# Fourth weight sum of the odd MLP units moved from an accumulating DMA to VectorE, and the final mean diagonal moved from VectorE to ScalarE

A Trainium2 kernel in raw Bass, reviewed for correctness before it was run.

## The reference

~~~python
import math
import jax, jax.numpy as jnp
from jax import lax
import numpy as np
D_MODEL = 2048
BATCH = 1
SEQ = 256
DEPTH = 2
CHUNK = 64
N_MIXERS = 2
N_ATTN_LAYERS = (DEPTH + 1) // 2
N_GLA_LAYERS = DEPTH // 2
DIFF_HEAD_DIM = 128
DIFF_HEADS = D_MODEL // (2 * DIFF_HEAD_DIM)
Q_BLOCK = 128
GLA_HEADS = 4
GLA_KEY_DIM = D_MODEL // 2
GLA_VAL_DIM = D_MODEL
GLA_DK = GLA_KEY_DIM // GLA_HEADS
GLA_DV = GLA_VAL_DIM // GLA_HEADS
GLA_GATE_RANK = 16
GLA_GATE_TAU = 16.0
D_FF = 4 * D_MODEL
DN_ALPHA = (2.0 * DEPTH) ** 0.25
DN_BETA = (8.0 * DEPTH) ** -0.25
LN_EPS = 1e-5
RMS_EPS = 1e-6
kernel_name = "hybrid_diffattn_gla_deepnorm_encoder"
def layer_norm(x, g, b):
    xf = x.astype(jnp.float32)
    mu = jnp.mean(xf, axis=-1, keepdims=True)
    xc = xf - mu
    var = jnp.mean(xc * xc, axis=-1, keepdims=True)
    y = xc * lax.rsqrt(var + LN_EPS) * g.astype(jnp.float32) + b.astype(jnp.float32)
    return y.astype(x.dtype)
def rms_norm(x, g):
    xf = x.astype(jnp.float32)
    y = xf * lax.rsqrt(jnp.mean(xf * xf, axis=-1, keepdims=True) + RMS_EPS) * g.astype(jnp.float32)
    return y.astype(x.dtype)
def diff_attention(x, w_qkv, w_o, lam, subln, lam_init):
    B, S, _ = x.shape
    H, d = DIFF_HEADS, DIFF_HEAD_DIM
    qkv = x @ w_qkv
    q, k, v = jnp.split(qkv, [2 * H * d, 4 * H * d], axis=-1)
    q = q.reshape(B, S, H, 2, d) * (d ** -0.5)
    k = k.reshape(B, S, H, 2, d)
    v = v.reshape(B, S, H, 2 * d)
    lamf = lam.astype(jnp.float32)
    lam_full = (jnp.exp(jnp.sum(lamf[0] * lamf[1])) - jnp.exp(jnp.sum(lamf[2] * lamf[3]))
                + lam_init)
    k_chunk = jnp.arange(S) // CHUNK
    def block(i):
        q_blk = lax.dynamic_slice_in_dim(q, i * Q_BLOCK, Q_BLOCK, axis=1)
        s = jnp.einsum('bqhjd,bkhjd->bhjqk', q_blk, k).astype(jnp.float32)
        q_chunk = (i * Q_BLOCK + jnp.arange(Q_BLOCK)) // CHUNK
        allowed = k_chunk[None, :] <= q_chunk[:, None]
        s = jnp.where(allowed, s, -jnp.inf)
        p = jax.nn.softmax(s, axis=-1)
        w = p[:, :, 0] - lam_full * p[:, :, 1]
        return jnp.einsum('bhqk,bkhe->bqhe', w.astype(v.dtype), v)
    o = lax.map(block, jnp.arange(S // Q_BLOCK))
    o = o.transpose(1, 0, 2, 3, 4).reshape(B, S, H, 2 * d)
    o = rms_norm(o, subln) * (1.0 - lam_init)
    return o.reshape(B, S, H * 2 * d) @ w_o
def gla(x, w_in, w_gk2, b_gk, g_norm, w_o):
    B, S, _ = x.shape
    H, dk, dv = GLA_HEADS, GLA_DK, GLA_DV
    nc = S // CHUNK
    proj = x @ w_in
    q, k, v, r, z = jnp.split(
        proj, [GLA_KEY_DIM, 2 * GLA_KEY_DIM, 2 * GLA_KEY_DIM + GLA_VAL_DIM,
               2 * GLA_KEY_DIM + 2 * GLA_VAL_DIM], axis=-1)
    gk = z @ w_gk2 + b_gk
    log_a = jax.nn.log_sigmoid(gk.astype(jnp.float32)) / GLA_GATE_TAU
    def to_chunks(t, dh):
        return t.astype(jnp.float32).reshape(B, nc, CHUNK, H, dh).transpose(1, 0, 3, 2, 4)
    q = to_chunks(q, dk) * (dk ** -0.5)
    k = to_chunks(k, dk)
    v = to_chunks(v, dv)
    b = jnp.cumsum(to_chunks(log_a, dk), axis=3)
    b_last = b[:, :, :, -1:, :]
    q_dec = q * jnp.exp(b)
    k_inv = k * jnp.exp(-b)
    k_st = k * jnp.exp(b_last - b)
    causal = jnp.tril(jnp.ones((CHUNK, CHUNK), dtype=bool))
    attn = jnp.einsum('nbhtd,nbhsd->nbhts', q_dec, k_inv)
    attn = jnp.where(causal, attn, 0.0)
    o_intra = jnp.einsum('nbhts,nbhsv->nbhtv', attn, v)
    def step(state, inp):
        q_c, k_c, v_c, bl_c = inp
        o_c = jnp.einsum('bhtk,bhkv->bhtv', q_c, state)
        state = (jnp.exp(bl_c)[:, :, 0, :, None] * state
                 + jnp.einsum('bhsk,bhsv->bhkv', k_c, v_c))
        return state, o_c
    state0 = jnp.zeros((B, H, dk, dv), jnp.float32)
    _, o_inter = lax.scan(step, state0, (q_dec, k_st, v, b_last))
    o = (o_intra + o_inter).transpose(1, 0, 3, 2, 4).reshape(B, S, H, dv)
    o = rms_norm(o, g_norm).reshape(B, S, GLA_VAL_DIM) * jax.nn.silu(r.astype(jnp.float32))
    return o.astype(x.dtype) @ w_o
def squared_relu_mlp(x, w1, w2):
    return jnp.square(jax.nn.relu(x @ w1)) @ w2
def setup_inputs(seed: int = 0) -> dict:
    key = jax.random.key(seed)
    ks = jax.random.split(key, 20)
    D = D_MODEL
    NA, NG = N_ATTN_LAYERS, N_GLA_LAYERS
    def nrm(k, shape, scale):
        return jax.random.normal(k, shape, jnp.float32) * scale
    x = nrm(ks[0], (BATCH, SEQ, D), 1.0)
    qk_cols = 4 * DIFF_HEADS * DIFF_HEAD_DIM
    v_cols = 2 * DIFF_HEADS * DIFF_HEAD_DIM
    attn_w_qkv = jnp.concatenate(
        [nrm(ks[1], (NA, D, qk_cols), D ** -0.5),
         nrm(ks[2], (NA, D, v_cols), D ** -0.5 * DN_BETA)], axis=-1)
    attn_w_o = nrm(ks[3], (NA, v_cols, D), v_cols ** -0.5 * DN_BETA)
    attn_lambda = nrm(ks[4], (NA, 4, DIFF_HEAD_DIM), 0.1)
    attn_subln = 1.0 + nrm(ks[5], (NA, 2 * DIFF_HEAD_DIM), 0.01)
    gla_w_in = jnp.concatenate(
        [nrm(ks[6], (NG, D, 2 * GLA_KEY_DIM), D ** -0.5),
         nrm(ks[7], (NG, D, GLA_VAL_DIM), D ** -0.5 * DN_BETA),
         nrm(ks[8], (NG, D, GLA_VAL_DIM), D ** -0.5),
         nrm(ks[9], (NG, D, GLA_GATE_RANK), D ** -0.5)], axis=-1)
    gla_w_gk2 = nrm(ks[10], (NG, GLA_GATE_RANK, GLA_KEY_DIM), GLA_GATE_RANK ** -0.5)
    gla_b_gk = nrm(ks[11], (NG, GLA_KEY_DIM), 0.01)
    gla_norm = 1.0 + nrm(ks[12], (NG, GLA_DV), 0.01)
    gla_w_o = nrm(ks[13], (NG, GLA_VAL_DIM, D), GLA_VAL_DIM ** -0.5 * DN_BETA)
    mlp_w1 = nrm(ks[14], (DEPTH, D, D_FF), D ** -0.5 * DN_BETA)
    mlp_w2 = nrm(ks[15], (DEPTH, D_FF, D), D_FF ** -0.5 * DN_BETA)
    ln_g = 1.0 + nrm(ks[16], (DEPTH, 2, D), 0.01)
    ln_b = nrm(ks[17], (DEPTH, 2, D), 0.01)
    return {"x": x,
            "attn_w_qkv": attn_w_qkv, "attn_w_o": attn_w_o,
            "attn_lambda": attn_lambda, "attn_subln": attn_subln,
            "gla_w_in": gla_w_in, "gla_w_gk2": gla_w_gk2, "gla_b_gk": gla_b_gk,
            "gla_norm": gla_norm, "gla_w_o": gla_w_o,
            "mlp_w1": mlp_w1, "mlp_w2": mlp_w2,
            "ln_g": ln_g, "ln_b": ln_b}
def reference(x, attn_w_qkv, attn_w_o, attn_lambda, attn_subln,
              gla_w_in, gla_w_gk2, gla_b_gk, gla_norm, gla_w_o,
              mlp_w1, mlp_w2, ln_g, ln_b):
    h = x
    for i in range(DEPTH):
        j = i // N_MIXERS
        if i % N_MIXERS == 0:
            lam_init = 0.8 - 0.6 * math.exp(-0.3 * i)
            y = diff_attention(h, attn_w_qkv[j], attn_w_o[j], attn_lambda[j],
                               attn_subln[j], lam_init)
        else:
            y = gla(h, gla_w_in[j], gla_w_gk2[j], gla_b_gk[j], gla_norm[j], gla_w_o[j])
        h = layer_norm(DN_ALPHA * h + y, ln_g[i, 0], ln_b[i, 0])
        f = squared_relu_mlp(h, mlp_w1[i], mlp_w2[i])
        h = layer_norm(DN_ALPHA * h + f, ln_g[i, 1], ln_b[i, 1])
    return h
_drawn_inputs = setup_inputs
def setup_inputs(seed=0):
    import zlib
    import numpy as np
    out = dict(_drawn_inputs(seed))
    spreads = {}
    factors = {'attn_subln': 8.0, 'gla_b_gk': 8.0, 'gla_norm': 8.0, 'ln_g': 2.692, 'ln_b': 2.732}
    for name, (base, spread) in spreads.items():
        noise = np.random.default_rng([zlib.crc32(name.encode()), seed]).standard_normal(out[name].shape)
        drawn = base * np.exp(spread * noise) if base else spread * noise
        out[name] = __import__('jax').numpy.asarray(drawn.astype(out[name].dtype))
    for name, factor in factors.items():
        out[name] = (out[name] * factor).astype(out[name].dtype)
    return out
~~~

## The kernel before

This version passed the check below.

Parts that the change does not touch are left out, as marked.

~~~python
import math
from contextlib import ExitStack
import concourse.bass as bass
from concourse import mybir
F32 = mybir.dt.float32
F32R = mybir.dt.float32r
ALU = mybir.AluOpType
ACT = mybir.ActivationFunctionType
P = 128
D = 2048
SEQ = 256
TB = SEQ // P
KT = D // P
COLS = 512
TILES = 4
KPT = KT // TILES
QUARTERS = D // COLS
DEPTH = 2
FF = 4 * D
CHUNKS = FF // D
CHUNK = 64
HEADS = 8
DH = 128
PAIRS = HEADS // 2
LAM_INIT = 0.8 - 0.6 * math.exp(-0.3 * 0)
Q_SCALE = DH ** -0.5
MASKED = -3.0e38
GLA_HEADS = 4
KEY = D // 2
DK = KEY // GLA_HEADS
DKT = DK // P
DV = D // GLA_HEADS
RANK = 16
TAU = 16.0
GLA_Q_SCALE = DK ** -0.5
KEY_STEPS = 1 + 2 * DKT
ALPHA = (2.0 * DEPTH) ** 0.25
LN_EPS = 1e-5
RMS_EPS = 1e-6
HALVES = 8
FGS = 2 * (HALVES - 1)
FG = 3
MLP_STEPS = 2 + FG * FGS + 2
MLP_LOADS = 2 + FGS + 2
G_V = (2, None, None, 13)
G_UNIT = (3, 6)
G_Q = (0, 3, 9, 11)
G_K = (1, 6, 10, 12)
G_WO = 14
LOADED_UNIT = (3, 4)
LOADED_Q = (0, None, 5, 7)
LOADED_K = (1, None, 6, 8)
LOADED_V = (2, None, None, 9)
AHEAD_WO = G_WO - 10
UNIT_UPS = 2 * len(G_UNIT)
OUT_STEPS = QUARTERS + 1
G_MLP = [G_WO + OUT_STEPS, 0]
G_GLA = G_MLP[0] + MLP_STEPS
G_VR = G_GLA + 4
HEAD_TILES = 11
G_GWO = G_VR + HEAD_TILES * GLA_HEADS // 4
G_MLP[1] = G_GWO + OUT_STEPS
AHEAD_GLA = AHEAD_WO + 1 + MLP_STEPS - MLP_LOADS
AHEAD_GWO = AHEAD_GLA + G_GWO - G_VR - 2 * GLA_HEADS
AHEAD_MLP = [AHEAD_WO + 1, AHEAD_GWO + 1]
COLS_MLP = [2 * PAIRS, 2 * PAIRS + 4 * CHUNKS + 4]
COLS_GLA = 2 * PAIRS + 4 * CHUNKS
PRODUCTS = 7
ADDS = PRODUCTS - 1
RES_OUT = 14
RES_GWO = RES_OUT + ADDS * FGS + 8
RES_MLP = [RES_OUT, RES_GWO + RES_OUT]
ROWS_WO = 2
V_COPIES = 4
ROWS_MLP = [ROWS_WO + 2, 0]
ROWS_VR = ROWS_MLP[0] + 2
ROWS_GWO = ROWS_VR
ROWS_MLP[1] = ROWS_GWO + 2
S1, S2, S3, S4 = range(4)
SCORES_AT = ((1, 2), (5, 6), (5, 6), (1, 2))
FIRST_AT = (5, 4, 4, 5)
MIXED_AT = ((3, 7), (7, 4), (7, 4), (3, 7))
WEIGHED_AT = ((6, 7), (1, 2), (1, 2), (5, 6))
TURNED_AT = ((6, 7), (3, 0), (3, 0), (7, 5))
V_ROWS_AT = (None, (0, 3), (2, 1), None)
REST = ((0, 2), (1, 2), (0, 3), (1, 3))
LAST = ((2, 0), (2, 1), (3, 0), (3, 1))
U_WO = 0
U_GWO = 1
FORMED_WO = 0
FORMED_GLA = 4 + 4 * (HALVES - 1)
FORMED_GWO = FORMED_GLA + 4
FORMED = [FORMED_WO + 4, FORMED_GWO + 4]
U_AT = (0, 2, 4, 7)
P_AT = (1, 3, 5, 6, 8, 9, 10)
UP_SLOTS = 2
ADDED = ({0: 1, 1: 2, 2: 3, 4: 4, 6: 5, 5: 6}, {0: 1, 1: 2, 2: 3, 4: 4, 5: 5, 6: 6})
KEPT_BANK = (6, 7)
HEAD_AT = {name: at for at, name in enumerate(("p0", "p1", "p3", "p2", "p5", "p4", "v2", "p6", "v3", "r2", "r3"))}
HEAD_RAW = {"p0": 0, "p1": 0, "p2": 0, "p3": 3, "p4": 1, "p5": 2, "p6": 0, "v2": 3, "v3": 2, "r2": 1, "r3": 0}
FORM_SUM = {S1: 1, S3: 2, S2: 3, S4: 4}
FORM_HI = {S1: 1, S3: 2, S2: 3, S4: 4}
FORM_LO = {S1: 1, S2: 2, S3: 3, S4: 4}
GLA_HI = {S1: 1, S2: 2, S3: 3, S4: 4}
GLA_LO = {S1: 1, S2: 2, S4: 3, S3: 4}
BANK = 4
LN_BANKS = (5, 6, 7)
def build(nc, x, attn_w_qkv, attn_w_o, attn_lambda, attn_subln, gla_w_in, gla_w_gk2, gla_b_gk,
          gla_norm, gla_w_o, mlp_w1, mlp_w2, ln_g, ln_b, out):
    ctx = ExitStack()
    with ctx:
        def sb(name, shape, dt=F32):
            return ctx.enter_context(nc.sbuf_tensor(name, shape, dt))
        def sem(name):
            return ctx.enter_context(nc.semaphore(name))
# ... lines 116 to 120 left out
        X = sb("X", [P, KT, 2, SEQ], F32R)
# ... lines 122 to 135 left out
        F = nc.alloc_sbuf_tensor_at("F", [P, KT, 2, SEQ], F32R, offset=f_at)
        G = nc.alloc_sbuf_tensor_at("G", [P, GLA_HEADS, DKT, 4, SEQ], F32, offset=f_at)
        G_QD, G_D, G_R = range(3)
# ... lines 139 to 230 left out
        ps = ctx.enter_context(nc.psum_tensor("ps", [P, 8, COLS], F32))
# ... lines 232 to 359 left out
        w_qkv = attn_w_qkv[0].rearrange("(t p) n -> p t n", p=P)
        w_o = attn_w_o[0].rearrange("(t p) n -> p t n", p=P)
        w_in = gla_w_in[0].rearrange("(t p) n -> p t n", p=P)
        w_go = gla_w_o[0].rearrange("(t p) n -> p t n", p=P)
        w_1 = [mlp_w1[m].rearrange("(t p) n -> p t n", p=P) for m in range(DEPTH)]
        w_2 = [mlp_w2[m].rearrange("(t p) n -> p t n", p=P) for m in range(DEPTH)]
        x_rows = x[0].rearrange("(t p) n -> p t n", p=P)
        out_rows = out[0].rearrange("(t p) n -> p t n", p=P)
        def blk(t):
            return slice(t * P, (t + 1) * P)
        first_bank = ((LN_BANKS[0], LN_BANKS[1]), (LN_BANKS[2], BANK))
        def place(L, i):
            return (i % TB, i // TB) if L == 0 else (i // QUARTERS, i % QUARTERS)
        def head_slot(h, role):
            return role if h % 2 == 0 else 3 - role
        def first_slot(i):
            return 0 if i % 2 == 0 else 3
        def unit_up_slot(j):
            return (j + 1) % UP_SLOTS
        def unit_up_count(u, j):
            return 16 * (2 * u + j // 2 + 1)
        block = ctx.enter_context(nc.Block())
        @block.sync
        def _(sp):
            def load_group(g, w, col, row=0):
                for j in range(TILES):
                    sp.wait_ge(lo_ready, 4 * g + j - 3)
                    sp.dma_start(raw[:, j], w[:, bass.ds(row + KPT * j, KPT), bass.ds(col, COLS)]
                                 ).then_inc(raw_full[j], 16)
            def load_quarters(g, w, row, q):
                for j, (k, n) in enumerate(((0, 0), (0, 1), (1, 1), (1, 0))):
# ... lines 391 to 441 left out
            load_unit_up(1, 0)
            sp.wait_ge(lo_ready, at + P_AT[3] + 1)
            load_unit(1, 3, 0, 0)
            sp.wait_ge(lo_ready, at + U_AT[3] + 1)
            load_unit_up(1, 1)
            for p, slot, k, n in ((4, 1, 0, 1), (5, 2, 1, 1), (6, 0, 1, 0)):
                sp.wait_ge(lo_ready, at + P_AT[p] + 1)
                load_unit(1, slot, k, n)
            at = 4 * G_UNIT[1]
# ... lines 451 to 454 left out
            for j in range(TILES):
                sp.wait_ge(lo_ready, at + P_AT[3 + j] + 1)
                sp.dma_start(raw[:, j], w_qkv[:, KPT * j:KPT * (j + 1), 2 * COLS:3 * COLS]).then_inc(raw_full[j], 16)
            load_group(G_K[2], w_qkv, D + 2 * COLS)
# ... lines 459 to 465 left out
            def load_up(m, i, j):
                h, e = i // 2 + 1, i % 2
                c = D // 2 * h + COLS * e
                sp.dma_start(up_raw[j % UP_SLOTS][:, :, :], w_1[m][:, KPT * j:KPT * (j + 1), c:c + COLS]
                             ).then_inc(up_full[j % UP_SLOTS], 16)
            def load_down(m, i, slot, k, n):
                t, c = KPT * (2 * (i // 2) + k), COLS * (2 * (i % 2) + n)
                sp.dma_start(raw[:, slot], w_2[m][:, t:t + KPT, c:c + COLS]).then_inc(raw_full[slot], 16)
            def load_mlp(m):
                g0 = G_MLP[m]
# ... lines 476 to 480 left out
                load_down(m, 0, 0, 0, 0)
                load_up(m, 0, 1)
                for slot, k, n in ((1, 0, 1), (2, 1, 1), (3, 1, 0)):
                    sp.wait_ge(lo_ready, 4 * (g0 + 1) + slot + 1)
                    load_down(m, 0, slot, k, n)
                for i in range(FGS):
                    at = 4 * (g0 + 2 + FG * i)
                    plain = i == FGS - 1
                    sp.wait_ge(lo_ready, at + U_AT[0] + 1)
                    load_up(m, i, 2)
                    sp.wait_ge(lo_ready, at + U_AT[1] + 1)
                    load_up(m, i, 3)
                    if not plain:
                        sp.wait_ge(lo_ready, at + U_AT[2] + 1)
                        load_up(m, i + 1, 0)
                    sp.wait_ge(lo_ready, at + P_AT[3] + 1)
                    load_down(m, i + 1, first_slot(i + 1), 0, 0)
                    if not plain:
                        sp.wait_ge(lo_ready, at + U_AT[3] + 1)
                        load_up(m, i + 1, 1)
                    sp.wait_ge(lo_ready, at + P_AT[4] + 1)
                    load_down(m, i + 1, 1, 0, 1)
                    sp.wait_ge(lo_ready, at + P_AT[5] + 1)
                    load_down(m, i + 1, 2, 1, 0 if plain else 1)
                    sp.wait_ge(lo_ready, at + P_AT[6] + 1)
                    load_down(m, i + 1, first_slot(i), 1, 1 if plain else 0)
                at = 4 * (g0 + 2 + FG * FGS)
                for j, (q, k) in enumerate(LAST):
                    sp.wait_ge(lo_ready, at + j + 1)
                    load_down(m, FGS + 1, j, k, q - 2)
            load_mlp(0)
            sp.wait_ge(lo_ready, 4 * (G_MLP[0] + 2 + FG * (FGS - 1)) + U_AT[3] + 1)
            for i in range(P // RANK):
                sp.dma_start(gk2_raw[RANK * i:RANK * (i + 1), :], gla_w_gk2[0]).then_inc(gk2_loaded, 16)
            with sp.Fori(0, 4) as q:
                load_group(q + G_GLA, w_in, COLS * q)
# ... lines 517 to 553 left out
        def _(pool):
# ... lines 555 to 557 left out
            def out_sum(u, w):
                pool.wait_ge(w_summed, 3 * u + 1)
                pool.dma_start(raw[:, 1], w[:, KPT:2 * KPT, 2 * COLS:3 * COLS], accum_op=ALU.add).then_inc(w_added, 16)
            def third_sum(u):
                t, c = KPT * (2 * u + 1), 2 * D + COLS
                pool.wait_ge(v_w_summed, 2 * u + 1)
                pool.dma_start(raw[:, 1], w_qkv[:, t:t + KPT, c + COLS:c + 2 * COLS], accum_op=ALU.add
                               ).then_inc(v_w3_added, 16)
            def fourth_sum(u):
                t, c, a = KPT * (2 * u + 1), 2 * D + COLS, first_slot(u)
                pool.wait_ge(lo_ready, 4 * G_UNIT[u] + P_AT[2] + 1)
                pool.dma_start(raw[:, a], w_qkv[:, t:t + KPT, c:c + COLS], accum_op=ALU.add).then_inc(v_w4_added, 16)
            def weight_sums(m):
                for i in range(FGS):
                    t, c, u = KPT * (2 * (i // 2) + 1), 2 * COLS * (i % 2), FGS * m + i
                    pool.wait_ge(t_summed, 2 * u + 1)
                    pool.dma_start(raw[:, 1], w_2[m][:, t:t + KPT, c + COLS:c + 2 * COLS], accum_op=ALU.add
                                   ).then_inc(t3_added, 16)
                    pool.wait_ge(lo_ready, 4 * (G_MLP[m] + 2 + FG * i) + P_AT[2] + 1)
                    pool.dma_start(raw[:, first_slot(i)], w_2[m][:, t:t + KPT, c:c + COLS], accum_op=ALU.add
                                   ).then_inc(t4_added, 16)
            def scale_residual(L):
                for i in range(TB * QUARTERS):
                    t, q = place(L, i)
                    pool.wait_ge(ln_turned, 8 * L + i + 1)
                    r = res[:, t, q * COLS:(q + 1) * COLS]
                    pool.tensor_scalar(r, r, ALPHA, None, ALU.mult).then_inc(res_scaled, 1)
            def ln_powers(L):
                for t in range(TB):
                    pool.wait_ge(ln_var, 2 * (L - 1) + t + 1)
                    pool.tensor_tensor(ln_rstd[:, t, 1:2], ln_rstd[:, t, 0:1], minus_half[:, 0:1],
                                       ALU.pow).then_inc(ln_pow, 1)
            def rms_power(n, hp):
                pool.wait_ge(ms_ready, n + 1)
                pool.tensor_tensor(rms_rstd[:, hp, 1, :], rms_rstd[:, hp, 0, :], minus_half[:, :],
                                   ALU.pow).then_inc(rms_pow, 1)
# ... lines 594 to 630 left out
            weight_sums(0)
            pool.wait_ge(w_used, 4 * (G_MLP[0] + 2 + FG * (FGS - 1)) + P_AT[5] + 1)
            load_gb(0, 1)
            ln_powers(2)
# ... lines 635 to 658 left out
            def gain_r(h, t):
                pool.wait_ge(r_gated, 2 * h + t + 1)
                pool.tensor_tensor(silu_r[:, t, :], silu_r[:, t, :], gla_gain, ALU.mult).then_inc(r_gained, 1)
            head_sums(0, 3)
            pool.wait_ge(form_lo, FORMED_GLA + 4)
# ... lines 664 to 683 left out
            weight_sums(1)
            pool.wait_ge(w_used, 4 * (G_MLP[1] + 2 + FG * (FGS - 1)) + P_AT[5] + 1)
            load_gb(1, 1)
            ln_powers(4)
# ... lines 688 to 1334 left out
        def _(act):
# ... lines 1336 to 1440 left out
            def unit_hi(u, p):
# ... lines 1442 to 1449 left out
                else:
                    act.wait_ge(v_w4_added, 16 * u + 16)
                act.wait_ge(w_used, 4 * G_UNIT[u] + P_AT[p] - 3)
                act.activation(hi[:, P_AT[p] % 4], raw[:, slot], ACT.Copy
                               ).then_inc(hi_ready, 2 if p == PRODUCTS - 1 else 1)
            def v_form_high(u):
                for i, f in enumerate((S1, S3, S2, S4)):
                    act.wait_ge(v_form_summed, 4 * u + i + 1)
                    act.activation(v_form[u][:, f, :, 0, :], v_whole[u][:, f, :, 1, :], ACT.Copy).then_inc(v_form_hi, 1)
            def keep_v(at, p, bank, scale=1.0):
                act.wait_ge(w_used, 4 * G_UNIT[0] + max(P_AT[p], P_AT[1]) + 1)
                act.activation(v_unit_rows[:, at, :], ps[:, bank, :], ACT.Copy, scale=scale).then_inc(v_kept, 1)
            split_some(1, 3)
            copy_halves(0, 0, 0, qk_half, 1, Q_SCALE)
# ... lines 1464 to 1562 left out
            def ln_window(g, L):
                if L == 4:
                    act.wait_ge(w_used, 4 * g)
                    act.activation(end_ident[:, :], ident[:, :], ACT.Copy).then_inc(end_idents, 1)
                    act.activation(end_minus[:, 0, :], ident[:, :], ACT.Copy, scale=-1.0).then_inc(end_idents, 1)
                    for q in range(QUARTERS - 1):
                        act.wait_ge(end_scaled, q + 1)
# ... lines 1570 to 1585 left out
            def form_hi_of(s, formed):
                act.wait_ge(form_summed, formed + FORM_SUM[s])
                act.activation(forms[:, s, :, 0, :], form_place[s], ACT.Copy).then_inc(form_hi, 1)
            def up_hi(m, i, j):
                g = FG * i + (G_MLP[m] + 2)
                act.wait_ge(up_full[j % UP_SLOTS], 32 * i + (16 * (2 * FGS * m + j // UP_SLOTS + 1 + UNIT_UPS)))
                act.wait_ge(w_used, 4 * g + U_AT[j] - 3)
                act.activation(hi[:, U_AT[j] % 4], up_raw[j % UP_SLOTS][:, :, :], ACT.Copy).then_inc(hi_ready, 1)
            def down_hi(m, i, c, p):
                g, f, u = FG * i + (G_MLP[m] + 2), i + (G_MLP[m] + 2 - AHEAD_MLP[m]), i + FGS * m
                a, d = first_slot(c), first_slot(c + 1)
                slot = (a, a, a, d, 1, 2, a)[p]
                if p in (0, 3, 5):
                    act.wait_ge(raw_full[slot], 16 * f + 16)
                elif p in (1, 2):
                    act.wait_ge(t_summed, 2 * u + p)
                elif p == 4:
                    act.wait_ge(t3_added, 16 * u + 16)
                else:
                    act.wait_ge(t4_added, 16 * u + 16)
                act.wait_ge(w_used, 4 * g + P_AT[p] - 3)
                act.activation(hi[:, P_AT[p] % 4], raw[:, slot], ACT.Copy
                               ).then_inc(hi_ready, 2 if p == PRODUCTS - 1 else 1)
            def right_halves(n, e, par, used, lo_count, formed):
                act.wait_ge(w_used, used)
                if lo_count is not None:
                    act.wait_ge(f_lo, lo_count)
                if formed is not None:
                    act.wait_ge(form_lo, formed)
                for s in range(2):
                    act.activation(hidden[e][:, 2 * s:2 * s + 2, :], ps[:, 4 * par + 2 * s:4 * par + 2 * s + 2, SEQ:],
                                   ACT.Copy).then_inc(half_copied, 1)
            def squared_relu(n, e, k, half, end=False):
                h = hidden[e]
                for s in range(2):
# ... lines 1621 to 1720 left out
            act.wait_ge(gk_act, 2)
            act.activation(gk_tmp, gk_tmp, ACT.Exp, scale=-1.0).then_inc(gk_act, 1)
            act.wait_ge(gk_act, 3)
            act.activation(gk_tmp, gk_tmp, ACT.Ln, bias=1.0).then_inc(gk_act, 1)
# ... lines 1725 to 1729 left out
            odd_chunks = cum.rearrange("p i (b c t) -> p i b c t", b=2, c=2)[:, :, :, 1, :]
            act.activation(q_decays[:, :, :, 1, :], odd_chunks, ACT.Exp, scale=1.0 / TAU).then_inc(decays_ready, 1)
            copy_halves(G_GLA, COLS_GLA, 0, gla_half)
            split_hi(G_GLA + 2, 0, G_GLA + 2 - AHEAD_GLA)
# ... lines 1734 to 1736 left out
            for j in (1, 2):
                split_hi(G_GLA + 2, j, G_GLA + 2 - AHEAD_GLA)
            act.activation(k_decays[:, :, :, 1, :], odd_chunks, ACT.Exp, scale=-1.0 / TAU).then_inc(decays_ready, 1)
            act.activation(k_decays[:, :, :, 0, :], to_last[:, :, 0::2, :], ACT.Exp, scale=1.0 / TAU
                           ).then_inc(decays_ready, 1)
            act.activation(Gf[:, :, G_R, CHUNK:P], to_last[:, :, 1, :], ACT.Exp, scale=1.0 / TAU
                           ).then_inc(decays_ready, 1)
            act.activation(chunk_decay[:, :, :],
                           cum.rearrange("p i (c t) -> p i c t", t=CHUNK)[:, :, 1:3, CHUNK - 1],
                           ACT.Exp, scale=1.0 / TAU).then_inc(decays_ready, 1)
            copy_halves(G_GLA + 1, COLS_GLA + 1, 1, gla_half)
            split_hi(G_GLA + 2, 3, G_GLA + 2 - AHEAD_GLA)
# ... lines 1749 to 1849 left out
                    split_hi(G_GWO, 0, G_GWO - AHEAD_GWO)
                    v_high(h)
                    split_hi(G_GWO, 1, G_GWO - AHEAD_GWO)
                    head_squares(h)
                    split_hi(G_GWO, 2, G_GWO - AHEAD_GWO)
            sigmoid_block(h, 0)
            sigmoid_block(h, 1)
            split_hi(G_GWO, 3, G_GWO - AHEAD_GWO)
            o_hi_gla(h, 0)
            o_hi_gla(h, 1)
            split_all(G_GWO + 1, G_GWO + 1 - AHEAD_GWO)
            seven_hi(G_GWO + 2, G_GWO + 2 - AHEAD_GWO, U_GWO, FORMED_GWO)
            split_all(G_GWO + 4, G_GWO + 3 - AHEAD_GWO)
            ln_window(G_GWO + 4, 3)
            mlp(1, 3)
            act.wait_ge(ln_quarter, 8 * 3 + TB * QUARTERS + 1)
            c = slice(2 * COLS + SEQ, 3 * COLS)
            act.dma_start(out_rows[:, 1, c], res[:, 1, c]).then_inc(out_stored, 16)
        @block.vector
        def _(dve):
            def split_lo(g, j):
                dve.wait_ge(hi_ready, 4 * g + j + 1)
                dve.tensor_tensor(lo[:, j], raw[:, j], hi[:, j].bitcast(F32), ALU.subtract).then_inc(lo_ready, 1)
            def split_some(g, n):
                for j in range(n):
                    split_lo(g, j)
            def split_all(g):
                split_some(g, TILES)
            def x_lo_quarter(L, i):
                t, q = place(L, i)
                dve.wait_ge(x_hi, 8 * L + i + 1)
# ... lines 1881 to 1905 left out
            def softmax_max(n, hp):
# ... lines 1907 to 1924 left out
                dve.wait_ge(maxes, 4 * n + 4)
                dve.tensor_scalar(neg_max[:, :], row_max[:, :], -1.0, None, ALU.mult).then_inc(neg_max_ready, 1)
            def mix_maps(n, hp):
                dve.wait_ge(exps_done, 4 * n + 4)
                dve.reciprocal(inv_sum[:, :], row_sum[:, :]).then_inc(mix, 1)
                dve.wait_ge(mix, 4 * n + 1)
                dve.tensor_scalar(neg_lam_inv[:, :], inv_sum[:, 2:4], neg_lam[:, 0:1], None, ALU.mult).then_inc(mix, 1)
                dve.wait_ge(mix, 4 * n + 2)
                for t, (a, b) in enumerate(((0, P), (P, 384))):
                    dve.tensor_scalar(probs[:, 1, a:b], probs[:, 1, a:b], neg_lam_inv[:, t:t + 1], None,
                                      ALU.mult).then_inc(mix, 1)
                dve.wait_ge(mix, 4 * n + 4)
                if hp:
# ... lines 1938 to 1942 left out
            def normalise(n, hp):
                dve.wait_ge(sq_done, 2 * n + 2)
                dve.tensor_scalar(rms_rstd[:, hp, 0, :], sq_sum[:, hp, :], 1.0 / SEQ, RMS_EPS,
                                  ALU.mult, ALU.add).then_inc(ms_ready, 1)
                dve.wait_ge(rms_pow, n + 1)
                for t in range(TB):
                    dve.scalar_tensor_tensor(out=o_norms[n // 2][:, hp, t, :],
                                             in0=ps[:, WEIGHED_AT[n // 2][hp], t * SEQ:(t + 1) * SEQ],
                                             scalar=rms_rstd[:, hp, 1, t:t + 1], in1=subln,
                                             op0=ALU.mult, op1=ALU.mult).then_inc(o_normed, 1)
            def o_lo_head(n, hp):
                dve.wait_ge(o_hi, n + 1)
                dve.tensor_tensor(F[:, 2 * n:2 * n + 2, 1, :],
                                  ps[:, TURNED_AT[n // 2][hp], :].rearrange("p (e t) -> p e t", e=2),
                                  F[:, 2 * n:2 * n + 2, 0, :].bitcast(F32), ALU.subtract).then_inc(o_lo, 1)
            def add_halves(n, par, dst, scale=None):
                for s in range(2):
                    dve.wait_ge(half_copied, 2 * n + (s + 1))
# ... lines 1961 to 1964 left out
                    else:
                        dve.scalar_tensor_tensor(out=dst[:, 2 * s:2 * s + 2, :], in0=left, scalar=scale, in1=qk_half,
                                                 op0=ALU.mult, op1=ALU.add).then_inc(halves_added, 1)
            def qk_low(n, src, high, dst):
                for s in range(2):
# ... lines 1970 to 1982 left out
            def unit_sum(u, j):
                a = first_slot(u)
                dve.wait_ge(raw_full[j], 16 * LOADED_UNIT[u] + 16)
                dve.wait_ge(lo_ready, 4 * G_UNIT[u] + P_AT[j - 1] + 1)
                dve.tensor_tensor(raw[:, a], raw[:, a], raw[:, j], ALU.add).then_inc(v_w_summed, 1)
            def v_add(u, p, at, bank, op=ALU.add):
                dve.wait_ge(w_used, 4 * G_UNIT[u] + P_AT[p] + 1)
                r = v_unit_rows[:, at, :]
                dve.tensor_tensor(r, r, ps[:, BANK + bank, :], op).then_inc(v_added, 1)
# ... lines 1992 to 2019 left out
            for i in range(2):
                dve.tensor_tensor_reduce(lam_rows[:, 2 * i, :], lam_rows[:, 2 * i, :], lam_rows[:, 2 * i + 1, :],
                                         1.0, 0.0, ALU.mult, ALU.add, lam_parts[:, i:i + 1]).then_inc(lam_dots, 1)
            dve.wait_ge(wz_hi_ready, 1)
            dve.tensor_tensor(wz[:, :, 0, RANK:2 * RANK], wz_raw, wz[:, :, 0, 0:RANK].bitcast(F32), ALU.subtract).then_inc(set_up, 1)
            dve.tensor_scalar(subln, subln, 1.0 - LAM_INIT, None, ALU.mult).then_inc(set_up, 1)
            dve.wait_ge(lam_exps, 1)
            dve.tensor_scalar(neg_lam[:, :], lam_parts[:, 3:4], lam_parts[:, 2:3], LAM_INIT,
# ... lines 2028 to 2142 left out
            LN_STEPS = 2 * QUARTERS + TB * (1 + QUARTERS)
            def ln_start(L, t):
                at = ln_at(L, t)
                dve.wait_ge(ln_dve, at)
                n = QUARTERS + (1 if L == 4 and t else 0)
                dve.bn_aggr(ln_mean_var[:, t, :], ln_stats[:, t, 0:n].rearrange("p a b -> p (a b)")).then_inc(ln_dve, 1)
                dve.wait_ge(ln_dve, at + 1)
                dve.tensor_scalar(ln_rstd[:, t, 0:1], ln_mean_var[:, t, 1:2], LN_EPS, None,
                                  ALU.add).then_inc(ln_var, 1)
                dve.wait_ge(gb_loaded, 32 * L)
            def centre(L, t, q):
                c = slice(q * COLS, (q + 1) * COLS)
                dve.scalar_tensor_tensor(out=res[:, t, c], in0=res[:, t, c], scalar=ln_mean_var[:, t, 0:1],
                                         in1=ln_gb[:, 0, c], op0=ALU.subtract, op1=ALU.mult).then_inc(ln_dve, 1)
            def scale(L, t, q):
                c = slice(q * COLS, (q + 1) * COLS)
                if q == 0:
                    dve.wait_ge(ln_pow, 2 * (L - 1) + t + 1)
                dve.wait_ge(ln_dve, ln_at(L, t) + 2 + q)
                dve.scalar_tensor_tensor(out=res[:, t, c], in0=res[:, t, c], scalar=ln_rstd[:, t, 1:2],
                                         in1=ln_gb[:, 1, c], op0=ALU.mult, op1=ALU.add).then_inc(ln_quarter, 1)
            def ln_at(L, t):
                late = 0 if t else TB if L in (1, 3) else 1
# ... lines 2166 to 2195 left out
            def mlp_window(g, r, rows, L):
                def end_scale(i):
                    dve.tensor_tensor(end_g[:, i, :], res[:, 1, i * COLS:(i + 1) * COLS],
                                      ln_gb[:, 0, i * COLS:(i + 1) * COLS], ALU.mult).then_inc(end_scaled, 1)
                def end_low(i):
                    dve.wait_ge(end_hi_ready, i + 1)
# ... lines 2202 to 2236 left out
                add_residual(1, COLS * 2, (w_used, 4 * g + 2), 0)
                stats_of(1, 2, r + 7)
                end_scale(2)
                scale(L, 0, 2)
                end_low(2)
                scale(L, 0, 3)
                add_residual(1, COLS * 3, (w_used, 4 * g + 4), 4)
                middle = COLS * 3 + SEQ
                dve.wait_ge(res_added, r + 8)
                dve.bn_stats(ln_stats[:, 1, 3, :], res[:, 1, COLS * 3:middle]).then_inc(ln_dve, 1)
                dve.wait_ge(w_used, 4 * g + 5)
                dve.tensor_tensor(res[:, 1, middle:], res[:, 1, middle:], ps[:, 5, 0:SEQ], ALU.add).then_inc(res_added, 1)
                dve.wait_ge(res_added, r + 9)
                dve.bn_stats(ln_stats[:, 1, QUARTERS, :], res[:, 1, middle:]).then_inc(ln_dve, 1)
                ln_start(L, 1)
                dve.wait_ge(end_idents, 2)
                dve.tensor_scalar(end_minus[:, 1, :], end_minus[:, 0, :], ln_mean_var[:, 1, 0:1], None, ALU.mult
                                  ).then_inc(end_mean, 1)
                centre(L, 1, 3)
                dve.wait_ge(ln_pow, 2 * L)
                dve.wait_ge(ln_dve, ln_at(L, 1) + 2)
                for i, lo_col, n in ((3, 0, COLS), (0, 0, COLS), (1, 0, COLS), (2, 0, SEQ), (2, SEQ, SEQ)):
                    c = slice(i * COLS + lo_col, i * COLS + lo_col + n)
                    if i != 3:
                        dve.wait_ge(end_centred, i + 1)
                    dve.scalar_tensor_tensor(out=res[:, 1, c],
                                             in0=res[:, 1, c] if i == 3 else ps[:, 1 + i, lo_col:lo_col + n],
                                             scalar=ln_rstd[:, 1, 1:2], in1=ln_gb[:, 1, c], op0=ALU.mult,
                                             op1=ALU.add).then_inc(ln_quarter, 1)
            def quarter_lo(g, p, j):
                dve.wait_ge(hi_ready, 4 * g + p + 1)
                dve.tensor_tensor(lo[:, p % TILES], raw[:, j], hi[:, p % TILES].bitcast(F32), ALU.subtract
                                  ).then_inc(lo_ready, 2 if p == PRODUCTS - 1 else 1)
# ... lines 2270 to 2346 left out
                    dve.bn_stats(ln_stats[:, 1, q, :], res[:, 1, q * COLS:(q + 1) * COLS]).then_inc(ln_dve, 1)
            dve.wait_ge(res_scaled, 8)
            out_pair(G_WO, G_WO + 2 - AHEAD_WO, 0, FORMED_WO, (o_lo, 4), ROWS_WO, 2)
            ln_window(G_WO + 4, RES_OUT - 2, ROWS_WO + 1, 1, 0)
            def up_lo(m, i, j):
                lo_of(FG * i + (G_MLP[m] + 2), U_AT[j], up_raw[j % UP_SLOTS][:, :, :])
            def down_lo(m, i, c, p):
                a, d = first_slot(c), first_slot(c + 1)
                lo_of(FG * i + (G_MLP[m] + 2), P_AT[p], raw[:, (a, a, a, d, 1, 2, a)[p]], 2 if p == PRODUCTS - 1 else 1)
            def t_sum(m, i, c, j):
                f = i + (G_MLP[m] + 2 - AHEAD_MLP[m])
                a = first_slot(c)
                dve.wait_ge(raw_full[j], 16 * f + 16)
                dve.wait_ge(lo_ready, 4 * (FG * i + (G_MLP[m] + 2)) + P_AT[j - 1] + 1)
                dve.tensor_tensor(raw[:, a], raw[:, a], raw[:, j], ALU.add).then_inc(t_summed, 1)
            def add_product(m, i, c, p):
                g, r = FG * i + (G_MLP[m] + 2), ADDS * i + RES_MLP[m]
                t, n, bank, op = {0: (0, 0, 0, ALU.add), 1: (1, 1, 1, ALU.add), 2: (0, 1, 0, ALU.subtract),
                                  4: (1, 1, 0, ALU.subtract), 5: (0, 1, 1, ALU.add), 6: (1, 0, 0, ALU.add)}[p]
                col = 2 * (c % 2) + n
                dve.wait_ge(w_used, 4 * g + P_AT[p] + 1)
                dve.wait_ge(res_added, r + ADDED[c % 2][p - 3] if p in (4, 5) else r - ADDS)
                d = res[:, t, col * COLS:(col + 1) * COLS]
                dve.tensor_tensor(d, d, ps[:, BANK + bank, :], op).then_inc(res_added, 1)
            def add_halves(n, e, par):
                for s in range(2):
                    dve.wait_ge(half_copied, 2 * n + (s + 1))
                    h = hidden[e][:, 2 * s:2 * s + 2, :]
                    dve.tensor_tensor(h, ps[:, 4 * par + 2 * s:4 * par + 2 * s + 2, 0:SEQ], h, ALU.add
                                      ).then_inc(halves_added, 1)
            def f_lo_of(e, k, half, end=False):
# ... lines 2378 to 2445 left out
                down_lo(m, i + 1, nxt, 0)
            def odd_unit(m, i, c, last=False):
                n, nxt = i + (COLS_MLP[m] + 2), c + 1
                add_product(m, i - 1, c - 1, 6)
                t_sum(m, i, c, 1)
                up_lo(m, i, 1)
                down_lo(m, i, c, 1)
                add_product(m, i - 1, c - 1, 5)
                f_lo_of(0, 2 * i + (32 * m + 2), 1 - c // 2, last)
                t_sum(m, i, c, 2)
                add_product(m, i, c, 0)
                up_lo(m, i, 2)
                down_lo(m, i, c, 2)
                down_lo(m, i, c, 3)
                up_lo(m, i, 3)
                add_product(m, i, c, 1)
                add_product(m, i, c, 2)
                down_lo(m, i, c, 4)
                down_lo(m, i, c, 5)
                add_halves(n, 1, 0)
                add_product(m, i, c, 4)
                down_lo(m, i, c, 6)
                if last:
                    tail_lo(m, 0)
                    return
                up_lo(m, i + 1, 0)
                down_lo(m, i + 1, nxt, 0)
            def tail_lo(m, j):
                g = G_MLP[m] + 2 + FG * FGS
                dve.wait_ge(hi_ready, 4 * g + j + 1)
                dve.wait_ge(w_used, 4 * g + (-2, 0, -3, -3)[j])
# ... lines 2477 to 2543 left out
            def gla_q(u):
# ... lines 2545 to 2555 left out
                for s in range(2):
                    dve.wait_ge(halves_added, 2 * n + s + 1)
                    qd = G[:, 2 * u + s, :, G_QD, :]
                    dve.scalar_tensor_tensor(out=qd, in0=gla_qk[0][:, s], scalar=GLA_Q_SCALE, in1=qd,
                                             op0=ALU.mult, op1=ALU.mult).then_inc(q_ready, 1)
            def gla_k_sums(u):
                n = COLS_GLA + 2 + u
# ... lines 2563 to 2570 left out
            def gla_k(u, only=(0, 1)):
# ... lines 2572 to 2577 left out
                for s in only:
# ... lines 2579 to 2582 left out
                    r = G[:, h, :, G_R, :]
                    dve.tensor_tensor(d, d, k, ALU.mult).then_inc(key_step, 1)
                    for e in range(DKT):
                        dve.scalar_tensor_tensor(out=r[:, e, CHUNK:P], in0=r[:, e, CHUNK:P],
                                                 scalar=chunk_decay[:, 2 * h + e, 1:2], in1=k[:, e, CHUNK:P],
                                                 op0=ALU.mult, op1=ALU.mult).then_inc(key_step, 1)
                    dve.wait_ge(key_step, KEY_STEPS * h + 1)
                    for e in range(DKT):
                        dve.tensor_scalar(r[:, e, 0:CHUNK], d[:, e, 0:CHUNK], chunk_decay[:, 2 * h + e, 0:1], None,
                                          ALU.mult).then_inc(key_step, 1)
            def head_lo(h, name):
                n = HEAD_TILES * h + HEAD_AT[name]
# ... lines 2595 to 2640 left out
            def gate_r(h, t):
                dve.wait_ge(sig_ready, 2 * h + (t + 1))
                dve.tensor_tensor(silu_r[:, t, :], silu_r[:, t, :], sig, ALU.mult).then_inc(r_gated, 1)
            def norm_gla(h, t):
                if t == 0:
                    dve.wait_ge(grms_pow, h + 1)
                dve.wait_ge(r_gained, 2 * h + (t + 1))
                dve.scalar_tensor_tensor(out=gla_o[:, t, :], in0=ps[:, 6 + t, :], scalar=rms_rstd[:, 0, 1, t:t + 1],
                                         in1=silu_r[:, t, :], op0=ALU.mult, op1=ALU.mult).then_inc(go_normed, 1)
            def o_lo_gla(h, t):
                dve.wait_ge(go_hi, 2 * h + (t + 1))
# ... lines 2652 to 2772 left out
_INS = ["x", "attn_w_qkv", "attn_w_o", "attn_lambda", "attn_subln", "gla_w_in", "gla_w_gk2", "gla_b_gk",
        "gla_norm", "gla_w_o", "mlp_w1", "mlp_w2", "ln_g", "ln_b"]
_OUTS = [((1, SEQ, D), "float32")]
def kernel(**inputs):
# ... lines 2777 to 2782 left out
    for name in _INS:
        a = _np.ascontiguousarray(inputs[name])
        arrays[f"in_{name}_dram"] = a
        args.append(nc.dram_tensor(f"in_{name}_dram", a.shape, _mybir.dt.from_np(a.dtype), kind="ExternalInput").ap())
    for i, (shape, dtype) in enumerate(_OUTS):
        dt = _mybir.dt.from_np(_np.dtype(dtype))
        args.append(nc.dram_tensor(f"out_{i}_dram", shape, dt, kind="ExternalOutput").ap())
# ... lines 2790 to 2794 left out
~~~

## The change

Each seven-product MLP unit needs a fourth weight sum. In odd units the block to be added already lies in the other end slot of `raw`, so VectorE can add it there and save an accumulating DMA that fetches it from DRAM again. The load that reuses that slot is then held until the sum is done, and `sums_before` gives the `t_summed` counts for units that alternate two and three sums. Separately, the last layer norm's negated-mean diagonal is formed on ScalarE, so that VectorE can go straight from `ln_start` to `centre`.

~~~diff
--- before.py
+++ after.py
@@ -371,8 +371,10 @@
         def place(L, i):
             return (i % TB, i // TB) if L == 0 else (i // QUARTERS, i % QUARTERS)
         def head_slot(h, role):
             return role if h % 2 == 0 else 3 - role
+        def sums_before(u):
+            return 5 * (u // 2) + 2 * (u % 2)
         def first_slot(i):
             return 0 if i % 2 == 0 else 3
         def unit_up_slot(j):
             return (j + 1) % UP_SLOTS
@@ -492,13 +494,17 @@
                     load_up(m, i, 3)
                     if not plain:
                         sp.wait_ge(lo_ready, at + U_AT[2] + 1)
                         load_up(m, i + 1, 0)
-                    sp.wait_ge(lo_ready, at + P_AT[3] + 1)
-                    load_down(m, i + 1, first_slot(i + 1), 0, 0)
+                    if i % 2 == 0:
+                        sp.wait_ge(lo_ready, at + P_AT[3] + 1)
+                        load_down(m, i + 1, first_slot(i + 1), 0, 0)
                     if not plain:
                         sp.wait_ge(lo_ready, at + U_AT[3] + 1)
                         load_up(m, i + 1, 1)
+                    if i % 2:
+                        sp.wait_ge(t_summed, sums_before(FGS * m + i) + 3)
+                        load_down(m, i + 1, first_slot(i + 1), 0, 0)
                     sp.wait_ge(lo_ready, at + P_AT[4] + 1)
                     load_down(m, i + 1, 1, 0, 1)
                     sp.wait_ge(lo_ready, at + P_AT[5] + 1)
                     load_down(m, i + 1, 2, 1, 0 if plain else 1)
@@ -569,14 +575,15 @@
                 pool.dma_start(raw[:, a], w_qkv[:, t:t + KPT, c:c + COLS], accum_op=ALU.add).then_inc(v_w4_added, 16)
             def weight_sums(m):
                 for i in range(FGS):
                     t, c, u = KPT * (2 * (i // 2) + 1), 2 * COLS * (i % 2), FGS * m + i
-                    pool.wait_ge(t_summed, 2 * u + 1)
+                    pool.wait_ge(t_summed, sums_before(u) + 1)
                     pool.dma_start(raw[:, 1], w_2[m][:, t:t + KPT, c + COLS:c + 2 * COLS], accum_op=ALU.add
                                    ).then_inc(t3_added, 16)
-                    pool.wait_ge(lo_ready, 4 * (G_MLP[m] + 2 + FG * i) + P_AT[2] + 1)
-                    pool.dma_start(raw[:, first_slot(i)], w_2[m][:, t:t + KPT, c:c + COLS], accum_op=ALU.add
-                                   ).then_inc(t4_added, 16)
+                    if i % 2 == 0:
+                        pool.wait_ge(lo_ready, 4 * (G_MLP[m] + 2 + FG * i) + P_AT[2] + 1)
+                        pool.dma_start(raw[:, first_slot(i)], w_2[m][:, t:t + KPT, c:c + COLS], accum_op=ALU.add
+                                       ).then_inc(t4_added, 16)
             def scale_residual(L):
                 for i in range(TB * QUARTERS):
                     t, q = place(L, i)
                     pool.wait_ge(ln_turned, 8 * L + i + 1)
@@ -1597,13 +1604,15 @@
                 slot = (a, a, a, d, 1, 2, a)[p]
                 if p in (0, 3, 5):
                     act.wait_ge(raw_full[slot], 16 * f + 16)
                 elif p in (1, 2):
-                    act.wait_ge(t_summed, 2 * u + p)
+                    act.wait_ge(t_summed, sums_before(u) + p)
                 elif p == 4:
                     act.wait_ge(t3_added, 16 * u + 16)
+                elif u % 2:
+                    act.wait_ge(t_summed, sums_before(u) + 3)
                 else:
-                    act.wait_ge(t4_added, 16 * u + 16)
+                    act.wait_ge(t4_added, 8 * u + 16)
                 act.wait_ge(w_used, 4 * g + P_AT[p] - 3)
                 act.activation(hi[:, P_AT[p] % 4], raw[:, slot], ACT.Copy
                                ).then_inc(hi_ready, 2 if p == PRODUCTS - 1 else 1)
             def right_halves(n, e, par, used, lo_count, formed):
@@ -1861,8 +1870,11 @@
             seven_hi(G_GWO + 2, G_GWO + 2 - AHEAD_GWO, U_GWO, FORMED_GWO)
             split_all(G_GWO + 4, G_GWO + 3 - AHEAD_GWO)
             ln_window(G_GWO + 4, 3)
             mlp(1, 3)
+            act.wait_ge(end_idents, 2)
+            act.wait_ge(ln_var, 2 * 4)
+            act.activation(end_minus[:, 1, :], end_minus[:, 0, :], ACT.Copy, scale=ln_mean_var[:, 1, 0:1]).then_inc(end_mean, 1)
             act.wait_ge(ln_quarter, 8 * 3 + TB * QUARTERS + 1)
             c = slice(2 * COLS + SEQ, 3 * COLS)
             act.dma_start(out_rows[:, 1, c], res[:, 1, c]).then_inc(out_stored, 16)
         @block.vector
@@ -2248,11 +2260,8 @@
                 dve.tensor_tensor(res[:, 1, middle:], res[:, 1, middle:], ps[:, 5, 0:SEQ], ALU.add).then_inc(res_added, 1)
                 dve.wait_ge(res_added, r + 9)
                 dve.bn_stats(ln_stats[:, 1, QUARTERS, :], res[:, 1, middle:]).then_inc(ln_dve, 1)
                 ln_start(L, 1)
-                dve.wait_ge(end_idents, 2)
-                dve.tensor_scalar(end_minus[:, 1, :], end_minus[:, 0, :], ln_mean_var[:, 1, 0:1], None, ALU.mult
-                                  ).then_inc(end_mean, 1)
                 centre(L, 1, 3)
                 dve.wait_ge(ln_pow, 2 * L)
                 dve.wait_ge(ln_dve, ln_at(L, 1) + 2)
                 for i, lo_col, n in ((3, 0, COLS), (0, 0, COLS), (1, 0, COLS), (2, 0, SEQ), (2, SEQ, SEQ)):
@@ -2358,8 +2367,12 @@
                 a = first_slot(c)
                 dve.wait_ge(raw_full[j], 16 * f + 16)
                 dve.wait_ge(lo_ready, 4 * (FG * i + (G_MLP[m] + 2)) + P_AT[j - 1] + 1)
                 dve.tensor_tensor(raw[:, a], raw[:, a], raw[:, j], ALU.add).then_inc(t_summed, 1)
+            def fourth_sum(m, i, c):
+                a, d = first_slot(c), first_slot(c + 1)
+                dve.wait_ge(lo_ready, 4 * (FG * i + (G_MLP[m] + 2)) + P_AT[3] + 1)
+                dve.tensor_tensor(raw[:, a], raw[:, a], raw[:, d], ALU.add).then_inc(t_summed, 1)
             def add_product(m, i, c, p):
                 g, r = FG * i + (G_MLP[m] + 2), ADDS * i + RES_MLP[m]
                 t, n, bank, op = {0: (0, 0, 0, ALU.add), 1: (1, 1, 1, ALU.add), 2: (0, 1, 0, ALU.subtract),
                                   4: (1, 1, 0, ALU.subtract), 5: (0, 1, 1, ALU.add), 6: (1, 0, 0, ALU.add)}[p]
@@ -2457,8 +2470,9 @@
                 up_lo(m, i, 2)
                 down_lo(m, i, c, 2)
                 down_lo(m, i, c, 3)
                 up_lo(m, i, 3)
+                fourth_sum(m, i, c)
                 add_product(m, i, c, 1)
                 add_product(m, i, c, 2)
                 down_lo(m, i, c, 4)
                 down_lo(m, i, c, 5)
~~~

## The check

The check is the build for the chip, then a run in the instruction-level simulator with its race detector on. The run must end, and the outputs must be finite and agree with the reference within bounds. The ways it can end:

A. it passes
B. a data race: two accesses to the same memory (SBUF, PSUM or DRAM) that nothing orders, a PSUM bank conflict among them
C. a semaphore race: a wait that different increments can meet, or an increment or clear that is not ordered with a wait and can change what the wait sees
D. deadlock or hang: instructions wait on each other for ever, whether the build finds the cycle, the simulator stops, or the run times out
E. NaN or inf turns up in an output or on the way
F. wrong values: finite, but they differ from the reference by more than the check allows
G. a read of memory that was never written or still holds another tile's data, or an access out of bounds
H. the build refuses the kernel: no space, an operand or instruction that the hardware rules do not allow, or a check of the builder such as low-precision accumulation
I. the chip stops the program with an error

## The review, before the run

**Meaning of the fourth sum.** SP's loads for unit i put block (0,0) in `first_slot(i)`, (0,1) in slot 1, (1,1) in slot 2 and (1,0) in the other end slot. The old DMA added the DRAM rows of k=1, columns of n=0, which is block (1,0). `fourth_sum` adds `raw[:, d]` with `d = first_slot(c + 1)`, the same block in the same fp32 arithmetic.

**raw[a] and raw[d] inside `fourth_sum`.** It waits for `lo_ready` at `P_AT[3] + 1`.
- VectorE has then finished the low parts of products 2 (position 5) and 3 (position 6).
- Each low part waited on `hi_ready`, so ScalarE has finished reading both slots.
- ScalarE's product 3 waited on `raw_full[slot]`, so block (1,0) has landed.
- The second `t_sum` into raw[a] is ordered through `t_summed`, `hi_ready` and `lo_ready`.

**Reuse of raw[d].** On odd i, SP now waits for `sums_before(FGS * m + i) + 3` before loading the next (0,0) block, so the load follows the read. Even units keep the old wait, correctly, because their fourth sum still comes from DRAM. raw[a] is still reloaded only after `P_AT[6] + 1`.

**Counts.**
- `t_summed` gains 2 in even units and 3 in odd ones. `sums_before` gives 0, 2, 5, 7, 10 for u = 0 to 4. With FGS = 14, the second MLP starts at u = 14 with 35 = 7·5, so the parity of u equals that of i.
- ScalarE waits for +1, +2 and, on odd units, +3. Pool waits for +1 before its slot 1 accumulation.
- `t4_added` now rises only on even u. The wait `8 * u + 16` gives 16, 32, 48 for u = 0, 2, 4, which matches.
- `lo_ready` gains nothing new and stays at 12 per unit.

**Progress.** VectorE issues `fourth_sum` after `up_lo(m, i, 3)` and before the low parts of products 4 to 6. ScalarE's product 6 waits for it, and so does SP's next first load. SP issues `load_up(m, i + 1, 1)` first, at position 7, so nothing needed earlier is queued behind the new wait. Pool skips the odd accumulation and goes on to the next unit's `t_summed` wait. The last odd unit reaches `fourth_sum` before its `last` return, so the tail's first load is released too.

**Mean diagonal on ScalarE.**
- `ln_var` reaches 8 exactly at layer norm 4, t = 1. That instruction waited for `bn_aggr`, so `ln_mean_var[:, 1]` is written, and no later writer appears in the visible code.
- `end_idents` ≥ 2 covers `end_minus[:, 0]`, which ScalarE wrote itself. `end_mean` still gets one increment.
- The ScalarE skill page allows a per-partition [128,1] scale, and −1 times the mean is exact before output rounding.
- VectorE's `end_scale` and `end_low` precede `ln_start(L, 1)`, so the visible ScalarE window does not depend on the new instruction. A cycle would need a hidden wait inside `mlp(1, 3)` on `end_centred` or on a late `ln_quarter`; none is visible.

**PSUM and numerics.** The change adds no PSUM access and moves none. Bank use and matmul order are unchanged. The addition order of the weight sum is the same.

**Least trust.** `down_hi` now uses `u // 2` and the Python test `elif u % 2`, with `u = i + FGS * m`. The helpers take i and c separately and write `FG * i + (G_MLP[m] + 2)`, a style that suits a hardware-loop index. If the left-out ScalarE driver passes a symbolic i, the parity test could be refused. If it were always true, an even product 6 would wait for a third sum that only the next unit supplies, and the kernel would hang. SP and Pool visibly use Python ranges, and the ScalarE head loop looks unrolled because h is used after it. A plain integer is therefore likelier, and all counts then close.

Chances: A 0.75, B 0.04, C 0.02, D 0.07, E 0.01, F 0.03, G 0.01, H 0.06, I 0.01.

Forecast: A.

## The result

The version passed the check. It also gave the right result on a Trainium2 chip.

## Which parts matter

Each of these was run through the same check:

- the change without its part at lines 496 to 501 (from `sp.wait_ge(lo_ready, at + P_AT[3] + 1)`) of the kernel before: failed with a data race ("RaceCondition: Single-core race (core 0) / READ(raw) without proper synchronization with prior op WRITE(raw) that updates raw_full0 to 304, but this READ only waited on raw_full0 >= 288. The prior op is SDMA packets on HWDGE queue of SP (qSPDynamicHW) engines 0,1,2,3,4,5,6,7,8,9,10,11,12,13,14,15 (#99 on engine 0). / Prior Instruction I-284 :  SP DMACopy wait:S[lo_ready]>=103 out=[dt.float32@raw_set:[[8192, 128], [512, 4], [1, 512]]] in=[dt.float32@in_mlp_w2_dram_set+2097152:[[2048, 128], [262144, 4], [1, 512]]] queue=qSPDynamicHW mode=Copy oob_is_err=Tr")
- the change without its part at lines 573 to 578 (from `pool.wait_ge(t_summed, 2 * u + 1)`) of the kernel before: failed with a data race ("RaceCondition: Single-core race (core 0) / READ(raw) without proper synchronization with prior op WRITE(raw) that updates t4_added to 32, but this READ only waited on t4_added >= 16. The prior op is SDMA packets on SWDGE queue 0 (qPoolDynamic) engines 0,1,2,3,4,5,6,7,8,9,10,11,12,13,14,15 (#14 on engine 0). / Prior Instruction I-997 :  PL DMACopy wait:S[lo_ready]>=102 out=[dt.float32@raw_set+6144:[[8192, 128], [512, 4], [1, 512]]] in=[dt.float32@in_mlp_w2_dram_set+1049600:[[2048, 128], [262144, 4], [1, 512]]] queue=qPoolDynamic mode=Copy oob_is_err=True ")
- the change without its part at lines 1601 to 1865 (from `act.wait_ge(t_summed, 2 * u + p)`) of the kernel before: deadlocked ("DeadlockException: Deadlock detected! / simulate(): machine quiescent with 29 timeline(s) still parked — deadlock: /   core 0 I-14277: parked on SemWait { wait: SyncWait { sync_type: semaphore, id: 163, ant_name: Some("t4_added"), wait_mode: sem_ge_imm, wait_value: Some(32), wait_reg: None }, receive_overhead_ns: 4 }")

## Why

The change makes VectorE read one more slot of `raw` and makes `t_summed` advance unevenly. It holds because every consumer of those counts was moved together.

**Reuse of the slot that `fourth_sum` reads.** In an odd unit, `fourth_sum` reads `raw[:, d]` with `d = first_slot(c + 1)`. SP refills that slot with the next unit's first block.
- The new line `sp.wait_ge(t_summed, sums_before(FGS * m + i) + 3)` puts the refill after the read.
- With the old wait there was a data race. The printed load waits for `lo_ready` >= 103, which is 4 * (19 + 2 + 3) + 6 + 1, so m = 0 and i = 1.
- That load moves `raw_full0` to 304. Product 3 of unit 1 waits for 16 * 17 + 16 = 288, the value the message gives for the read. The message as printed here does not show the reader; `fourth_sum` fits, since it depends on that wait through `hi_ready` and `lo_ready`.

**Entry to `fourth_sum`.** Its wait at `P_AT[3] + 1` covers positions 0 to 6. The low parts of products 2 and 3 are then done, and before them ScalarE's reads of both slots. The block in `raw[:, d]` landed before product 3's high part. By the code, a wait one product earlier would still cover the reads of `raw[:, a]`, the slot that `fourth_sum` writes; product 3 reads `raw[:, d]`, which `fourth_sum` does not write; not run.

**The dropped accumulation.** Pool now skips odd units under `if i % 2 == 0:`. With the old Pool part there was a race on a write to `raw_set+6144`, which is slot 3, behind `lo_ready` >= 102. That is 96 + 5 + 1, the accumulation of unit 1. It takes `t4_added` to 32 while the read had waited only for 16. Keeping both the DMA and the VectorE sum would also add the block twice; the race stopped that run first.

**ScalarE's counts.** `t_summed` gains 2 in an even unit and 3 in an odd one, so `sums_before` gives 0, 2, 5, 7, 10. The second MLP starts at u = 14 with 35. `t4_added` rises only in even units, so `8 * u + 16` gives 16, 32, 48 at u = 0, 2, 4, and 128 at u = 14.

The run without the ScalarE part deadlocked on `t4_added` with value 32. The old text asks for `16 * u + 16` = 32 in product 6 of unit 1, where Pool has supplied only 16.
- The waiter comes first in code order: ScalarE, unit 1, product 6.
- The next increment is Pool's accumulation of unit 2. Before it, Pool waits for `t_summed` 6, which is the first sum of unit 2 on VectorE.
- VectorE reaches that sum only after the low part of product 6 of unit 1, which waits for ScalarE's `hi_ready`. So ScalarE waits for Pool, Pool for VectorE and VectorE for ScalarE.

**The mean diagonal.** ScalarE waits for `ln_var` 8, the last increment of the last layer norm, made after `bn_aggr` completed. `end_idents` 2 covers `end_minus[:, 0, :]`. `end_mean` still has a single increment. By the visible code, an earlier `ln_var` count, such as 7, would allow a read of the mean before the last layer norm writes it; not run.

**What is not settled.** The part left out at lines 1601 to 1865 also spans the new diagonal on ScalarE. That run stopped at `t4_added`, so no run isolates the move of the diagonal. Leaving out `fourth_sum` alone and keeping both writers of `end_minus[:, 1, :]` were not run. The reader that waits on `end_mean` is not shown. Nothing shown measures any gain in time.

## On a chip

The version gave the right result on a Trainium2 chip, so agreement there is shown for that run, though other timings are not. The ordering of DMA against VectorE rests on the semaphore waits in the code, and the Trainium skill page "DMA: Bandwidth & Descriptors" supports that: a wait on the completion semaphore is what orders later accesses of the same bytes after an accumulating DMA. The refill is ordered after VectorE's read by `t_summed`, which VectorE increments.

## The review in hindsight

The forecast was right. The deciding steps were the one on reuse, "so the load follows the read", and the count "`sums_before` gives 0, 2, 5, 7, 10 for u = 0 to 4". The left-out runs confirm that the parts with the new SP wait, the skipped odd accumulation and the new ScalarE counts are each needed; the new `t_summed` counts on Pool and ScalarE were not tested apart.

The doubt over `elif u % 2` with a symbolic index was a fair one. The pass closes it: the version built and ran to the end with right values. The hang described there has a close relative in the run without the ScalarE part, where an odd unit waits for an increment that only a later unit can supply.

No real flaw stands out in the steps. The claim that the diagonal's new place cannot form a cycle was properly limited to the visible code, and the pass supports it.

## What to carry to other kernels

When a buffer gains a new reader, check that the DMA that refills it waits for a count that covers this reader, and that the older readers are still covered if a wait is replaced; the older readers' count need not cover the new one, and the run with the old wait raced. Here the new count covers the older readers because `fourth_sum` itself waits for them. When a producer starts to signal in only some trips, recompute every wait on that semaphore from the cumulative count. An old formula can ask for an increment that only a later trip supplies, and here that was a deadlock. When an accumulating DMA is replaced by an engine instruction, remove the DMA in the same trips, since leaving it in raced.
